# A change to a kernel

A Trainium2 kernel in Tile for eight cores. Each change is traced through the code before it is run; then its result is given, and at the end why.

## The inputs

From the reference program:

~~~python
D_MODEL = 1024
BATCH = 1
SEQ = 512
DEPTH = 2
LRU_WIDTH = D_MODEL // 2
LRU_BLOCKS = 8
LRU_BLOCK = LRU_WIDTH // LRU_BLOCKS
CONV_WIDTH = 4
LRU_C = 8.0
RET_HEADS = 8
RET_DIM = 64
RET_WIDTH = RET_HEADS * RET_DIM
RET_CHUNK = 128
RET_THETA = 10000.0
AB_IN = 2 * LRU_WIDTH + 4 * RET_WIDTH
AB_OUT = LRU_WIDTH + RET_WIDTH
NSA_HEADS = 16
NSA_KV_GROUPS = 4
NSA_HEAD_DIM = 64
NSA_REP = NSA_HEADS // NSA_KV_GROUPS
KV_WIDTH = NSA_KV_GROUPS * NSA_HEAD_DIM
CMP_LEN = 32
CMP_STRIDE = 16
SLC_LEN = 64
SLC_TOPK = 16
WINDOW = 512
NSA_QBLOCK = 32
ROPE_THETA = 500000.0
ROT_DIM = NSA_HEAD_DIM // 4
NSA_IN = NSA_HEADS * NSA_HEAD_DIM + 6 * KV_WIDTH + 3 * NSA_HEADS
FFN_HIDDEN = ((8 * D_MODEL // 3 + 255) // 256) * 256
EPS = 1e-6
NEG = -1e30
BIG = 1e30
N_EVEN = (DEPTH + 1) // 2
N_ODD = DEPTH // 2
kernel_name = 'hybrid_rglru_retention_nsa'
~~~

The reference program's inputs, by name, type and shape, before any split over the cores:

~~~text
x: bfloat16 [1, 512, 1024]
attn_norm: bfloat16 [2, 1024]
ab_w_in: bfloat16 [1, 1024, 3072]
conv_w: bfloat16 [1, 4, 512]
conv_b: bfloat16 [1, 512]
gate_a_w: bfloat16 [1, 8, 64, 64]
gate_a_b: bfloat16 [1, 512]
gate_x_w: bfloat16 [1, 8, 64, 64]
gate_x_b: bfloat16 [1, 512]
lru_lambda: bfloat16 [1, 512]
ab_w_out: bfloat16 [1, 1024, 1024]
nsa_w_in: bfloat16 [1, 1024, 2608]
cmp_pe_k: bfloat16 [1, 32, 64]
cmp_k_w1: bfloat16 [1, 2048, 64]
cmp_k_w2: bfloat16 [1, 64, 64]
cmp_pe_v: bfloat16 [1, 32, 64]
cmp_v_w1: bfloat16 [1, 2048, 64]
cmp_v_w2: bfloat16 [1, 64, 64]
nsa_w_out: bfloat16 [1, 1024, 1024]
ffn_norm: bfloat16 [2, 1024]
ffn_w1: bfloat16 [2, 1024, 2816]
ffn_w3: bfloat16 [2, 1024, 2816]
ffn_w2: bfloat16 [2, 2816, 1024]
final_norm: bfloat16 [1024]
~~~

## The kernel

This version passes the check below.

~~~python
import math
import numpy as np
import ml_dtypes
import concourse.bass as bass
from concourse import mybir
BF = mybir.dt.bfloat16
F32 = mybir.dt.float32
AF = mybir.ActivationFunctionType
OP = mybir.AluOpType
AX = mybir.AxisListType
GROUP = [list(range(8))]
EPS = 1e-6
BIGNEG = -float(2.0 ** 100)
CORES = ("core_a", "core_b", "hbm")
def input_shard_spec():
    return {
        "x": (None, CORES, None),
        "conv_w": (None, None, CORES),
        "conv_b": (None, CORES),
        "gate_a_w": (None, CORES, None, None),
        "gate_a_b": (None, CORES),
        "gate_x_w": (None, CORES, None, None),
        "gate_x_b": (None, CORES),
        "lru_lambda": (None, CORES),
        "ffn_w1": (None, None, CORES),
        "ffn_w3": (None, None, CORES),
    }
def _bf(a):
    return np.ascontiguousarray(a).astype(ml_dtypes.bfloat16)
def _tables():
    t = {}
    t["ident"] = np.eye(128)
    k = np.arange(128)[:, None]
    q = np.arange(128)[None, :]
    t["mask"] = np.where(q <= k, 0.0, BIGNEG)
    pos = np.arange(512)
    end = np.arange(31) * 16 + 31
    mc = np.where(end[None, :] <= pos[:, None], 0.0, BIGNEG)
    t["maskc"] = mc.reshape(4, 128, 31).transpose(1, 0, 2).reshape(128, 124)
    inv = 10000.0 ** (-np.arange(0, 64, 2) / 64.0)
    ang = (pos[:, None] * inv).T
    c = np.concatenate([np.cos(ang), np.cos(ang)], 0)
    s = np.concatenate([np.sin(ang), np.sin(ang)], 0)
    t["rcos"] = np.concatenate([c, c * 0.125], 0)
    t["rsin"] = np.concatenate([s, s * 0.125], 0)
    p = np.zeros((128, 128))
    for b in (0, 64):
        for d in range(32):
            p[b + d + 32, b + d] = -1.0
            p[b + d, b + d + 32] = 1.0
    t["rperm"] = p
    inv = 500000.0 ** (-np.arange(0, 16, 2) / 16.0)
    ang = (pos[:, None] * inv).T
    c = np.concatenate([np.cos(ang), np.cos(ang), np.ones((48, 512))], 0)
    s = np.concatenate([np.sin(ang), np.sin(ang), np.zeros((48, 512))], 0)
    t["ncos"] = np.concatenate([c, c], 0)
    t["nsin"] = np.concatenate([s, s], 0)
    p = np.zeros((128, 128))
    for b in (0, 64):
        for d in range(8):
            p[b + d + 8, b + d] = -1.0
            p[b + d, b + d + 8] = 1.0
    t["nperm"] = p
    q31 = np.ones((128, 1))
    q31[:31] = 0.0
    t["q31"] = np.repeat(q31, 2, 1)
    names = ["ident", "rcos", "rsin", "rperm", "ncos", "nsin", "nperm", "mask", "maskc", "q31"]
    cols, off = {}, 0
    for n in names:
        cols[n] = (off, t[n].shape[1])
        off += t[n].shape[1]
    big = np.concatenate([t[n] for n in names], 1)
    dec = np.zeros((8, 128, 512))
    for h in range(8):
        lg = math.log1p(-(2.0 ** (-5.0 - h)))
        d = np.arange(512)[None, :] - np.arange(128)[:, None]
        dec[h] = np.where(d >= 0, np.exp(np.maximum(d, 0) * lg), 0.0)
    return cols, _bf(big), _bf(dec.reshape(8 * 128, 512))
def kernel(tc, ins, outs):
    nc = tc.nc
    cols, big_np, dec_np = _tables()
    big_d = nc.inline_tensor(big_np, name="const_tables")
    dec_d = nc.inline_tensor(dec_np, name="const_decay")
    nbig = big_np.shape[1]
    out = outs[0]
    def gate(dma, after):
        tc.add_manual_dep(dma.ins, after.ins.name,
                          mybir.DependencyInfo(mybir.DependencyClass.Sync, mybir.DependencyReason.DATA),
                          reason="pace weight loads")
    from contextlib import ExitStack
    with ExitStack() as st:
        W = st.enter_context(tc.sbuf_pool(name="weights", bufs=1))
        T = st.enter_context(tc.sbuf_pool(name="work", bufs=1))
        T2 = st.enter_context(tc.sbuf_pool(name="work2", bufs=2))
        st.enter_context(tc.manual_schedule(engines={mybir.EngineType.Activation, mybir.EngineType.SP, mybir.EngineType.DVE, mybir.EngineType.PE}))
        pid = nc.sync.partition_id()
        xm = T.tile([64, 1024], BF, name="xm")
        nc.sync.dma_start(out=xm[:], in_=ins["x"][0])
        gain_r = W.tile([40, 128], BF, name="gain_r")
        nc.scalar.dma_start(out=gain_r[0:16], in_=ins["attn_norm"].rearrange("l (k p) -> (l k) p", p=128))
        big = W.tile([128, nbig], BF, name="big")
        nc.sync.dma_start(out=big[:, 0:128], in_=big_d[:, 0:128])
        nab = cols["rperm"][0] + 128
        def tab(n):
            o, w = cols[n]
            return big[:, o:o + w]
        ident = tab("ident")
        small = W.tile([128, 16], BF, name="small")
        nc.vector.memset(small[:], 0.0)
        gw = W.tile([128, 128], BF, name="gw")
        nc.vector.memset(gw[:], 0.0)
        nc.scalar.dma_start(out=small[64:128, 6:7], in_=ins["lru_lambda"].rearrange("o c -> c o"), allow_slow_non_contiguous=True)
        wab = W.tile([128, 8, 384], BF, name="wab")
        dec = W.tile([128, 512], BF, name="dec")
        pe_r = W.tile([32, 128], BF, name="pe_r")
        order = [1, 0, 2, 3, 5, 4]
        def load_wab(i):
            eng, p_ = nc.sync, pid
            return eng.dma_start(
                out=wab[:, :, i * 64:(i + 1) * 64],
                in_=ins["ab_w_in"][0, :, bass.ds(p_ * 64 + order[i] * 512, 64)].rearrange("(k p) c -> p k c", p=128))
        for i in range(4):
            load_wab(i)
        nc.scalar.dma_start(out=small[0:64, 0:4], in_=ins["conv_w"][0].rearrange("k c -> c k"), allow_slow_non_contiguous=True)
        nc.scalar.dma_start(out=small[0:64, 4:5], in_=ins["conv_b"].rearrange("o c -> c o"), allow_slow_non_contiguous=True)
        nc.sync.dma_start(out=gw[0:64, 64:128], in_=ins["gate_a_w"][0, 0])
        nc.sync.dma_start(out=gw[0:64, 0:64], in_=ins["gate_x_w"][0, 0])
        nc.sync.dma_start(out=small[64:128, 5:6], in_=ins["gate_a_b"].rearrange("o c -> c o"), allow_slow_non_contiguous=True)
        nc.sync.dma_start(out=small[0:64, 5:6], in_=ins["gate_x_b"].rearrange("o c -> c o"), allow_slow_non_contiguous=True)
        def load_late():
            r = [nc.sync.dma_start(out=big[:, 128:nab], in_=big_d[:, 128:nab]), load_wab(5), load_wab(4)]
            r.append(nc.sync.dma_start(out=dec[:], in_=dec_d[bass.ds(pid * 128, 128), :]))
            nc.sync.dma_start(out=gain_r[16:32], in_=ins["ffn_norm"].rearrange("l (k p) -> (l k) p", p=128))
            nc.sync.dma_start(out=gain_r[32:40], in_=ins["final_norm"].rearrange("(k p) -> k p", p=128))
            nc.sync.dma_start(out=pe_r[:, 0:64], in_=ins["cmp_pe_k"][0])
            nc.sync.dma_start(out=pe_r[:, 64:128], in_=ins["cmp_pe_v"][0])
            return r
        ones = W.tile([128, 128], BF, name="ones")
        nc.vector.memset(ones[:], 1.0)
        avg = W.tile([128, 128], BF, name="avg")
        nc.vector.memset(avg[:], 1.0 / 1024)
        ones_f = W.tile([128, 1], F32, name="ones_f")
        nc.vector.memset(ones_f[:], 1.0)
        eps = W.tile([128, 1], F32, name="eps")
        nc.vector.memset(eps[:], EPS)
        avgf = W.tile([128, 1], F32, name="avgf")
        nc.vector.memset(avgf[:], 1.0 / 128)
        avg64 = W.tile([128, 128], BF, name="avg64")
        nc.vector.memset(avg64[:], 1.0 / 64)
        wos, w1, w3 = {}, {}, {}
        w2 = W.tile([128, 8, 3, 1024], BF, name="w2")
        w2s = [w2, w2]
        wn = W.tile([128, 8, 518], BF, name="wn")
        c1 = W.tile([128, 32, 128], BF, name="c1")
        c2k = W.tile([128, 128], BF, name="c2k")
        nc.vector.memset(c1[:], 0.0)
        nc.vector.memset(c2k[:], 0.0)
        c2v = W.tile([128, 64], BF, name="c2v")
        nc.vector.memset(c2v[:], 0.0)
        hid2 = W.tile([128, 8, 64], BF, name="hid2")
        nc.gpsimd.memset(hid2[:], 0.0)
        def load_wo():
            r = []
            wo = wos[0] = W.tile([128, 8, 1024], BF, tag="wo", name="wo")
            for q in range(4):
                for half in range(2):
                    r.append(nc.sync.dma_start(
                        out=wo[half * 64:half * 64 + 64, 2 * q:2 * q + 2],
                        in_=ins["ab_w_out"][0, half * 512 + q * 128:half * 512 + q * 128 + 128, :].rearrange("(r p) n -> p r n", p=64)))
            return r
        def load_w13(l):
            w1[l] = W.tile([128, 8, 352], BF, tag="w1", name="w1")
            w3[l] = W.tile([128, 8, 352], BF, tag="w3", name="w3")
            return [nc.sync.dma_start(out=w[l][:, 4 * h:4 * h + 4], in_=ins[n][l, 512 * h:512 * h + 512].rearrange("(k p) f -> p k f", p=128))
                    for h in range(2) for w, n in ((w1, "ffn_w1"), (w3, "ffn_w3"))]
        def load_w2(l, j, lo=0, hi=8):
            kk = 96 if j == 2 else 128
            return [nc.sync.dma_start(out=w2s[l][0:kk, c, j], in_=ins["ffn_w2"][l, c * 352 + j * 128:c * 352 + j * 128 + kk, :]) for c in range(lo, hi)]
        src_n = ins["nsa_w_in"][0]
        def re_n(a):
            return a.rearrange("(k p) c -> p k c", p=128)
        def load_wn(js):
            r = []
            g64 = (pid // 2) * 64
            for i, j in ((128, 2), (192, 4), (256, 0), (320, 1), (384, 3), (448, 5)):
                if i in js:
                    r.append(nc.sync.dma_start(out=wn[:, :, i:i + 64], in_=re_n(src_n[:, bass.ds(g64 + (1024 + j * 256), 64)])))
            return r
        def load_wq():
            return [nc.sync.dma_start(out=wn[:, :, 0:128], in_=re_n(src_n[:, bass.ds(pid * 128, 128)])),
                    nc.sync.dma_start(out=wn[:, :, 512:518], in_=re_n(src_n[:, bass.ds(pid * 6 + 2560, 6)]), allow_slow_non_contiguous=True)]
        ntr = cols["mask"][0]
        def load_ntab(i):
            a, b = ((nab, ntr), (ntr, nbig))[i]
            return [nc.sync.dma_start(out=big[:, a:b], in_=big_d[:, a:b])]
        def load_cmp():
            r = []
            for h in range(2):
                r.append(nc.sync.dma_start(out=c1[0:64, 16 * h:16 * h + 16, 0:64], in_=ins["cmp_k_w1"][0, 1024 * h:1024 * h + 1024].rearrange("(l d) e -> d l e", d=64)))
                r.append(nc.sync.dma_start(out=c1[64:128, 16 * h:16 * h + 16, 64:128], in_=ins["cmp_v_w1"][0, 1024 * h:1024 * h + 1024].rearrange("(l d) e -> d l e", d=64)))
            r.append(nc.sync.dma_start(out=c2k[0:64, 0:64], in_=ins["cmp_k_w2"][0]))
            r.append(nc.sync.dma_start(out=c2v[64:128, :], in_=ins["cmp_v_w2"][0]))
            return r
        def load_wno():
            wno = wos[1] = W.tile([128, 8, 1024], BF, tag="wo", name="wno")
            return [nc.sync.dma_start(out=wno[:, 2 * i:2 * i + 2], in_=ins["nsa_w_out"][0, 256 * i:256 * i + 256].rearrange("(r p) n -> p r n", p=128)) for i in range(4)]
        def paced(mm, load):
            for d in load():
                gate(d, mm)
        def prime(func):
            d = T2.tile([1, 1], F32, tag="prime", name="prime")
            nc.scalar.activation(d[:], ones_f[0:1], func)
        def load_wno():
            wno = wos[1] = W.tile([128, 8, 1024], BF, tag="wo", name="wno")
            return [nc.sync.dma_start(out=wno[:, 4 * i:4 * i + 4], in_=ins["nsa_w_out"][0, 512 * i:512 * i + 512].rearrange("(r p) n -> p r n", p=128)) for i in range(2)]
        qq = W.tile([128, 2, 512], BF, name="qq")
        kk = W.tile([128, 2, 512], BF, name="kk")
        kvc = W.tile([128, 512], BF, name="kvc")
        va = W.tile([128, 4, 2, 65], BF, name="va")
        kcp = W.tile([128, 128], BF, name="kcp")
        ge = W.tile([128, 128], BF, name="ge")
        vca = W.tile([128, 65], BF, name="vca")
        gt = W.tile([128, 4, 6], F32, name="gt")
        for t in (qq, kk):
            nc.gpsimd.memset(t[64:128], 0.0)
        pc = W.tile([128, 8, 128], BF, name="pc")
        nc.gpsimd.memset(pc[:], 0.0)
        nc.gpsimd.memset(kcp[:], 0.0)
        nc.gpsimd.memset(ge[:], 0.0)
        nc.gpsimd.memset(vca[:], 0.0)
        nc.gpsimd.memset(vca[0:31, 64:65], 1.0)
        nc.gpsimd.memset(va[:], 1.0)
        hT = T.tile([128, 8, 64], F32, name="hT")
        gT = W.tile([128, 40], F32, name="gT")
        def bcast_t(ap):
            return ap.unsqueeze(2).to_broadcast([128, 8, 64])
        def bcast_k(ap):
            return ap.unsqueeze(1).to_broadcast([128, 8, 64])
        last = {}
        def warm(P, src, n):
            ps = P.tile([128, 512], F32, tag="m", bufs=4, name="warm")
            for i in range(n):
                mm = nc.tensor.matmul(ps[:, 0:src.shape[-1]], ident, src, start=True, stop=True)
            return mm
        class Exchange:
            def __init__(self, gi=None, extra=()):
                self.extra = list(extra)
                self.dsts = []
                if gi is not None:
                    self.dsts = [T.tile([128, 2, 8, 64], BF, tag=f"hall{i}", bufs=2, name=f"hall{i}") for i in range(4)]
                    self.dsts.append(T.tile([128, 8, 64], F32, tag="rall", bufs=2, name="rall"))
                    if gi < 2:
                        self.dsts.append(T.tile([128, 8], F32, tag="rtall", bufs=2, name="rtall"))
                self.all = self.dsts + self.extra
                self.incs = {}
                self.cm = tc.collective(replica_groups=GROUP, shared_outs=[t[:] for t in self.all], sems=len(self.all) + 1)
                self.sent = []
                self.cc = self.cm.__enter__()
            def send(self, dst, src, pattern, repeat=True, view=None, own=False):
                i = [d is dst for d in self.all].index(True)
                kw = {"repeat" if repeat else "rearrange": pattern}
                if own:
                    kw["local_sem"] = self.cc.sems[len(self.all)]
                    self.sent.append(src)
                self.incs[i] = self.cc.remote_dma_broadcast_einops(dst[:] if view is None else view, src, remote_sem=self.cc.sems[i], **kw)
            def wait(self, dst):
                i = [d is dst for d in self.all].index(True)
                self.cc.wait_inc(self.cc.sems[i], self.incs[i], acquire=[dst[:]])
            def close(self):
                if self.sent:
                    n = nc.gpsimd.remote_dma_broadcast_local_sem_inc * len(self.sent)
                    self.cc.wait_inc(self.cc.sems[len(self.all)], n, acquire_for_writing=self.sent, block_collective=True)
                self.cm.__exit__(None, None, None)
        def gather(P, gi, produce, late=None, early=None, ex=None):
            ex = ex or Exchange(gi)
            hall, rall = ex.dsts[:4], ex.dsts[4]
            rtall = ex.dsts[5] if gi < 2 else None
            ps = None
            sqs = []
            def stat(q):
                nonlocal ps
                if q == 0:
                    ps = P.tile([128, 65], F32, tag="S", bufs=4, name="nrm")
                for k in range(2):
                    nc.tensor.matmul(ps[:, 0:64], avg[:], sqs[q][:, k], start=(q == 0 and k == 0), stop=(q == 3 and k == 1), skip_group_check=True)
                if gi < 2:
                    for t in range(2):
                        for k in range(2):
                            nc.tensor.matmul(ps[t * 64:t * 64 + 64, 64:65], sqs[q][:, k], avg[:, 0:1], start=False, stop=(q == 3 and k == 1), skip_group_check=True)
            for q in range(4):
                a, b = 2 * q, 2 * q + 2
                O = produce(q)
                if q:
                    stat(q - 1)
                if gi == 0:
                    nc.vector.tensor_copy(hT[:, a:b], O)
                else:
                    nc.vector.tensor_tensor(hT[:, a:b], hT[:, a:b], O, OP.add)
                hb = T.tile([128, 2, 64], BF, tag=f"hb{q}", name=f"hb{q}")
                nc.vector.tensor_tensor(hb[:], hT[:, a:b], gT[:, gi * 8 + a:gi * 8 + b].unsqueeze(2).to_broadcast([128, 2, 64]), OP.mult)
                ex.send(hall[q], hb[:], "R p k f -> S p k R f", own=True)
                sq = T.tile([128, 2, 64], BF, tag=f"sq{q}", name=f"sq{q}")
                nc.scalar.activation(sq[:], hT[:, a:b], AF.Square)
                sqs.append(sq)
            stat(3)
            ex.wait(hall[0])
            if early:
                early(hall)
            w = 65 if gi < 2 else 64
            rstd = T.tile([128, 65], F32, tag="rstd", name="rstd")
            rec = nc.scalar.activation(rstd[:, 0:w], ps[:, 0:w], AF.Abs_reciprocal_sqrt, bias=eps[:])
            if late and gi:
                paced(rec, late)
            ex.send(rall, rstd[:, 0:64], "R p f -> S p R f")
            if gi < 2:
                ex.send(rtall, rstd[:, 64:65], "R p f -> S p R f", view=rtall[:].unsqueeze(2))
            if gi == 0:
                paced(warm(P, hb[:].rearrange("p k t -> p (k t)"), 14), late)
            for t in ex.dsts[1:]:
                ex.wait(t)
            ex.close()
            last["rt"] = rtall
            return hall, rall[:].rearrange("p a b -> p (a b)")
        def hk(hall, k):
            return hall[k // 2][:, k % 2]
        def tok_scale():
            rt = T.tile([128, 4], F32, tag="rt", bufs=2, name="rt")
            for i in range(2):
                nc.vector.tensor_copy(rt[i * 64:i * 64 + 64], last["rt"][i * 64:i * 64 + 64, i::2])
            return rt
        def alltoall(ex, dst, src):
            ex.send(dst, src[:], "R p S f -> S p R f", False)
            ex.wait(dst)
        class Ffn:
            chunks = ((0, 128), (1, 128), (2, 96))
            def __init__(self, P, l):
                self.P, self.l, self.AB = P, l, {}
            def mms(self, hall, j, ks):
                if j not in self.AB:
                    self.AB[j] = [self.P.tile([128, 512], F32, tag="m", bufs=4, name=n) for n in "AB"]
                m = self.chunks[j][1]
                for ps, w in zip(self.AB[j], (w1[self.l], w3[self.l])):
                    for k in ks:
                        nc.tensor.matmul(ps[0:m, :], w[:, k, j * 128:j * 128 + m], hk(hall, k), start=(k == 0), stop=(k == 7))
            def early(self, hall):
                self.mms(hall, 0, range(2))
                self.mms(hall, 1, range(2))
        def ffn(P, f, hall, rall, pace={}, nxt=None):
            l = f.l
            prime(AF.Silu)
            hrs = [T.tile([128, 8, 64], BF, tag=f"hr{j}", bufs=2, name=f"hr{j}") for j in range(3)]
            ex = Exchange(nxt, hrs)
            for j, m in f.chunks:
                f.mms(hall, j, range(2, 8) if j < 2 else range(8))
                A, B = f.AB[j]
                s1 = T2.tile([128, 512], F32, tag="s1", name="s1")
                nc.vector.tensor_tensor(s1[0:m], A[0:m, :], rall[0:m], OP.mult)
                s2 = T2.tile([128, 512], F32, tag="silu", name="silu")
                nc.scalar.activation(s2[0:m], s1[0:m], AF.Silu)
                nc.vector.tensor_tensor(s2[0:m], s2[0:m], rall[0:m], OP.mult)
                hid = hid2 if j == 2 else T.tile([128, 8, 64], BF, tag=f"hid{j}", name=f"hid{j}")
                op = nc.vector.tensor_tensor(hid[0:m].rearrange("p s t -> p (s t)"), s2[0:m], B[0:m, :], OP.mult)
                if ("hid", j) in pace:
                    paced(op, pace["hid", j])
                ex.send(hrs[j], hid[:], "R p S f -> S p R f", False)
            prime(AF.Abs_reciprocal_sqrt)
            for j in range(3):
                ex.wait(hrs[j])
            if nxt is None:
                ex.close()
            O = quarters(P)
            def mm2(j, kk, ms):
                for m in ms:
                    for c in range(8):
                        mm = nc.tensor.matmul(O[m // 2][:, m % 2], w2s[l][0:kk, c, j, m * 128:m * 128 + 128], hrs[j][0:kk, c],
                                              start=(j == 0 and c == 0 and m % 2 == 0), stop=(j == 2 and c == 7), skip_group_check=True)
            def produce(q):
                if q == 0:
                    mm2(0, 128, range(8))
                    mm2(1, 128, range(8))
                mm2(2, 96, range(2 * q, 2 * q + 2))
                return O[q][:]
            return produce, ex
        def quarters(P):
            return [P.tile([128, 2, 64], F32, tag="S", bufs=4, name=f"O{i}") for i in range(3)] + [
                P.tile([128, 2, 64], F32, tag="S", bufs=4, name="O3")]
        def out_proj(P, recv, w, load=None):
            O = quarters(P)
            def produce(q):
                for m in range(2 * q, 2 * q + 2):
                    for c in range(8):
                        nc.tensor.matmul(O[m // 2][:, m % 2], w[:, c, m * 128:m * 128 + 128], recv[:, c, :], start=(c == 0), stop=(c == 7))
                return O[q][:]
            return produce
        prime(AF.Abs_reciprocal_sqrt)
        with tc.psum_pool(name="p0", bufs=1) as P:
            gp = P.tile([128, 40], BF, tag="m", bufs=4, name="gp")
            nc.tensor.transpose(gp[:, 0:16], gain_r[0:16], ident[0:16, 0:16])
            nc.vector.tensor_copy(gT[:, 0:16], gp[:, 0:16])
            def produce(q):
                xT = P.tile([128, 2, 64], BF, tag="m", bufs=4, name=f"xT{q}")
                for k in range(2):
                    nc.tensor.transpose(xT[:, k], xm[:, (2 * q + k) * 128:(2 * q + k) * 128 + 128], ident[0:64, 0:64])
                return xT[:]
            hall, rall = gather(P, 0, produce, lambda: load_late() + load_wo() + load_w13(0) + load_w2(0, 0, 0, 5))
        sm = W.tile([128, 12], F32, name="sm")
        lam = slice(64, 128)
        nlam, alam, e1, l1, sp, cneg, cpos = (sm[lam, i:i + 1] for i in range(7))
        hb = sm[:, 7:8]
        sf = W.tile([128, 16], F32, name="sf")
        nc.vector.tensor_copy(sf[:], small[:])
        nc.vector.tensor_scalar(hb, sf[:, 5:6], 0.5, None, OP.mult)
        nc.vector.tensor_scalar(nlam, small[lam, 6:7], -1.0, None, OP.mult)
        nc.vector.tensor_tensor(alam, nlam, small[lam, 6:7], OP.min)
        nc.vector.tensor_scalar(sp, nlam, 0.0, None, OP.max)
        nc.scalar.activation(e1, alam, AF.Exp)
        nc.scalar.activation(l1, e1, AF.Ln, bias=1.0)
        prime(AF.Exp)
        dg = W.tile([128, 4, 128], BF, name="dg")
        for k in range(4):
            nc.gpsimd.tensor_scalar(dg[:, k], ident, sf[:, k:k + 1], None, OP.mult)
        abr = T.tile([128, 8, 64], BF, tag="rcv", name="rcv")
        ex = Exchange(2, [abr])
        with tc.psum_pool(name="pab", bufs=1) as P, tc.sbuf_pool(name="ab", bufs=1) as B:
            xyp = B.tile([128, 516], BF, name="xyp")
            nc.gpsimd.memset(xyp[:, 0:3], 0.0)
            xc = B.tile([128, 512], BF, name="xc")
            nc.gpsimd.memset(xc[:], 0.0)
            pA = P.tile([128, 512], F32, name="pA")
            pB = P.tile([128, 512], F32, name="pB")
            pC = P.tile([128, 512], F32, name="pC")
            pV = P.tile([128, 4, 64], F32, name="pV")
            def proj(i, ps, ks=range(8)):
                for k in ks:
                    nc.tensor.matmul(ps[:], wab[:, k, i * 128:i * 128 + 128], hk(hall, k), start=(k == 0), stop=(k == 7))
            sr = B.tile([128, 512], F32, name="sr")
            nc.gpsimd.tensor_tensor(sr[:], tab("rsin"), rall, OP.mult)
            proj(0, pA, range(2))
            proj(1, pB, range(2))
            proj(0, pA, range(2, 8))
            nc.vector.tensor_tensor(xyp[:, 3:515], pA[:], rall, OP.mult)
            gz = B.tile([128, 512], F32, name="gz")[64:128]
            yb = xyp[64:128, 3:515]
            nc.gpsimd.tensor_tensor(gz[:], yb, yb, OP.mult)
            nc.gpsimd.tensor_scalar(gz[:], gz[:], 0.044715, 1.0, OP.mult, OP.add)
            nc.gpsimd.tensor_tensor(gz[:], gz[:], yb, OP.mult)
            cr = B.tile([128, 512], F32, name="cr")
            nc.vector.tensor_tensor(cr[:], tab("rcos"), rall, OP.mult)
            proj(1, pB, range(2, 8))
            t1 = B.tile([128, 512], BF, name="t1")
            nc.vector.tensor_tensor(t1[:], pB[:], cr[:], OP.mult)
            t2 = B.tile([128, 512], BF, name="t2")
            nc.vector.tensor_tensor(t2[:], pB[:], sr[:], OP.mult)
            wvm = W.tile([128, 8], F32, name="wvm")
            nc.vector.tensor_reduce(wvm[:], wab[:, :, 320:384], AX.X, OP.add)
            nc.vector.tensor_scalar(wvm[:], wvm[:], 1.0 / 64, None, OP.mult)
            wv = W.tile([128, 8, 64], BF, name="wv")
            nc.gpsimd.tensor_tensor(wv[:], wab[:, :, 320:384], wvm[:].unsqueeze(2).to_broadcast([128, 8, 64]), OP.subtract)
            pD = P.tile([128, 512], F32, tag="s2", name="pD")
            for k in range(4):
                nc.tensor.matmul(pD[:], dg[:, k], xyp[:, k:k + 512], start=(k == 0), stop=(k == 3))
            nc.scalar.activation(xc[0:64], pD[0:64, :], AF.Identity, bias=sf[0:64, 4:5])
            proj(2, pC, range(4))
            pG = P.tile([128, 512], F32, tag="s2", name="pG")
            nc.tensor.matmul(pG[:], gw[:], xc[:], start=True, stop=True)
            nc.vector.tensor_tensor(sp, sp, l1, OP.add)
            nc.vector.tensor_scalar(cneg, sp, -4.0, None, OP.mult)
            nc.vector.tensor_scalar(cpos, sp, 2.0, None, OP.mult)
            rt = tok_scale()
            proj(2, pC, range(4, 8))
            pR = P.tile([128, 512], F32, tag="s0", name="pR")
            nc.tensor.matmul(pR[:], ident, t1[:], start=True, stop=False)
            nc.tensor.matmul(pR[:], tab("rperm"), t2[:], start=False, stop=True)
            th = B.tile([128, 512], F32, name="th")
            nc.scalar.activation(th[:], pG[:], AF.Tanh, bias=hb, scale=0.5)
            qr = B.tile([64, 512], BF, name="qr")
            kr = B.tile([64, 512], BF, name="kr")
            gs = B.tile([64, 512], F32, name="gs")
            tt = B.tile([128, 512], F32, name="tt")[64:128]
            ix = B.tile([64, 512], F32, name="ix")
            n1 = B.tile([64, 512], F32, name="n1")
            thg = B.tile([64, 512], F32, name="thg")
            aa = B.tile([64, 512], F32, name="aa")
            nc.scalar.activation(tt[:], th[64:128], AF.Tanh, bias=cpos, scale=cpos)
            nc.scalar.activation(aa[:], th[64:128], AF.Exp, bias=cneg, scale=cneg)
            nc.vector.scalar_tensor_tensor(ix[:], th[0:64], 1.0, xc[0:64], OP.add, OP.mult)
            nc.vector.tensor_copy(kr[:], pR[64:128, :])
            nc.scalar.activation(qr[:], pR[0:64, :], AF.Copy)
            nc.vector.tensor_tensor(gs[:], pC[0:64, :], rall[0:64], OP.mult)
            nc.vector.tensor_scalar(tt[:], tt[:], 1e-24, None, OP.max)
            nc.vector.tensor_tensor(ix[:], ix[:], tt[:], OP.mult)
            nc.scalar.activation(gz[:], gz[:], AF.Tanh, scale=math.sqrt(2.0 / math.pi))
            nc.scalar.activation(thg[:], gs[:], AF.Tanh, scale=0.5)
            prime(AF.Abs_reciprocal_sqrt)
            nc.scalar.activation(n1[:], tt[:], AF.Abs_reciprocal_sqrt, scale=16.0)
            gel = B.tile([64, 512], BF, name="gel")
            nc.vector.scalar_tensor_tensor(gel[:], gz[:], 1.0, yb, OP.add, OP.mult)
            pO = P.tile([128, 4, 64], F32, name="pO")
            vb = B.tile([128, 4, 64], BF, name="vb")
            sds = []
            for J in range(4):
                n = 512 - 128 * J
                if J == 2:
                    for b in range(4):
                        for k in range(8):
                            nc.tensor.matmul(pV[:, b], hk(hall, k)[:, 2 * b:2 * b + 2, :].rearrange("p a t -> p (a t)"), wv[:, k], start=(k == 0), stop=(k == 7))
                pS = P.tile([128, 512], F32, tag=f"s{(J + 1) % 3}", name="pS")
                nc.tensor.matmul(pS[:, 0:n], kr[:, J * 128:J * 128 + 128], qr[:, J * 128:512], start=True, stop=True)
                sd = B.tile([128, n], BF, name=f"sd{J}")
                nc.vector.tensor_tensor(sd[:, 0:n], pS[:, 0:n], dec[:, 0:n], OP.mult)
                sds.append(sd)
            nc.vector.tensor_tensor(vb[:], pV[:], rt[:].unsqueeze(2).to_broadcast([128, 4, 64]), OP.mult)
            for I in range(4):
                for J in range(I + 1):
                    nc.tensor.matmul(pO[:, I], sds[J][:, (I - J) * 128:(I - J) * 128 + 128], vb[:, J], start=(J == 0), stop=(J == I))
            osq = B.tile([128, 4, 64], F32, name="osq")
            nc.scalar.activation(osq[:], pO[:], AF.Square)
            sg = thg
            nc.gpsimd.tensor_scalar(sg[:], thg[:], 0.5, 0.5, OP.mult, OP.add)
            nc.gpsimd.tensor_tensor(sg[:], sg[:], gs[:], OP.mult)
            hh = B.tile([64, 512], F32, name="hh")
            nc.vector.scalar_tensor_tensor(n1[:], aa[:], 1.0, n1[:], OP.add, OP.mult)
            nc.vector.tensor_tensor(ix[:], ix[:], n1[:], OP.mult)
            gv = B.tile([128, 4], F32, name="gv")
            nc.vector.tensor_reduce(gv[:], osq[:], AX.X, OP.add)
            nc.vector.tensor_tensor_scan(hh[:], aa[:], ix[:], 0.0, OP.mult, OP.add)
            nc.scalar.activation(gv[:], gv[:], AF.Abs_reciprocal_sqrt, bias=eps[:], scale=1.0 / 64)
            on = B.tile([128, 4, 64], BF, name="on")
            nc.vector.tensor_tensor(on[:], pO[:], gv[:].unsqueeze(2).to_broadcast([128, 4, 64]), OP.mult)
            pT = P.tile([64, 512], BF, tag="s2", name="pT")
            for b in range(4):
                nc.tensor.transpose(pT[:, b * 128:b * 128 + 128], on[:, b], ident)
            pW = P.tile([128, 512], F32, tag="s1", name="pW")
            for i in range(10):
                nc.tensor.matmul(pW[:, 0:256], ident, on[:].rearrange("p a b -> p (a b)"), start=True, stop=True)
            ab = B.tile([128, 8, 64], BF, name="ab")
            nc.vector.tensor_tensor(ab[0:64].rearrange("p a b -> p (a b)"), hh[:], gel[:], OP.mult)
            fin = nc.vector.tensor_tensor(ab[64:128].rearrange("p a b -> p (a b)"), pT[:], sg[:], OP.mult)
            paced(fin, lambda: load_w2(0, 0, 5, 8))
            alltoall(ex, abr, ab)
            gp2 = P.tile([128, 40], BF, tag="s0", name="gp2")
            nc.tensor.transpose(gp2[:], gain_r[:], ident[0:40, 0:40])
            nc.vector.tensor_copy(gT[:, 16:40], gp2[:, 16:40])
        P = st.enter_context(tc.psum_pool(name="main", bufs=1))
        f0 = Ffn(P, 0)
        hall, rall = gather(P, 2, out_proj(P, abr, wos[0]), lambda: load_w2(0, 1) + load_w2(0, 2, 0, 2), f0.early, ex)
        prod, ex = ffn(P, f0, hall, rall, {
            ("hid", 0): lambda: load_w2(0, 2, 2, 8),
            ("hid", 2): lambda: load_wq() + load_wn((128, 192)) + load_ntab(0) + load_ntab(1),
        }, nxt=1)
        def bank(n):
            return P.tile([128, 512], F32, tag="m", bufs=4, name=n)
        pnsa = {}
        def nproj(hall, n, ks):
            if n not in pnsa:
                pnsa[n] = bank(n)
            c = {"pQ": 0, "pK": 128, "pKV": 256}[n]
            for k in ks:
                nc.tensor.matmul(pnsa[n][:], wn[:, k, c:c + 128], hk(hall, k), start=(k == 0), stop=(k == 7))
        def nsa_early(hall):
            nproj(hall, "pQ", range(2))
            nproj(hall, "pK", range(2))
        hall, rall = gather(P, 1, prod, lambda: load_wn((256, 320)) + load_cmp() + load_wn((384, 448)) + load_wno() + load_w13(1) + load_w2(1, 0) + load_w2(1, 1, 0, 4), nsa_early, ex)
        prime(AF.Exp)
        orc = T.tile([128, 8, 64], BF, tag="rcv", name="rcv")
        ex = Exchange(3, [orc])
        with tc.sbuf_pool(name="nsa", bufs=1) as B:
            if True:
                cr = B.tile([128, 512], F32, name="ncr")
                nc.vector.tensor_tensor(cr[:], tab("ncos"), rall, OP.mult)
                sr = B.tile([128, 512], F32, name="nsr")
                nc.gpsimd.tensor_tensor(sr[:], tab("nsin"), rall, OP.mult)
                rt = tok_scale()
                rth = B.tile([128, 4], F32, name="rth")
                nc.vector.tensor_scalar(rth[:], rt[:], 0.5, None, OP.mult)
                pQ, pK = pnsa["pQ"], pnsa["pK"]
                def rot_mul(src):
                    a1 = B.tile([128, 512], BF, tag="a1", bufs=2, name="a1")
                    a2 = B.tile([128, 512], BF, tag="a2", bufs=2, name="a2")
                    nc.vector.tensor_tensor(a1[:], src[:], cr[:], OP.mult)
                    nc.vector.tensor_tensor(a2[:], src[:], sr[:], OP.mult)
                    return a1, a2
                def rot_add(a, dst, sc):
                    pp = P.tile([128, 512], F32, tag="S", bufs=4, name="rp")
                    nc.tensor.matmul(pp[:], ident, a[0][:], start=True, stop=False)
                    nc.tensor.matmul(pp[:], tab("nperm"), a[1][:], start=False, stop=True)
                    def evac(h):
                        nc.scalar.activation(dst[0:64, h], pp[64 * h:64 * h + 64, :], AF.Copy, scale=sc)
                    evac(0)
                    return evac
                nproj(hall, "pQ", range(2, 8))
                aq = rot_mul(pQ)
                nproj(hall, "pK", range(2, 8))
                ak = rot_mul(pK)
                pT = P.tile([128, 32], BF, tag="S", bufs=4, name="pT")
                nc.tensor.transpose(pT[:], pe_r[:], ident[0:32, 0:32])
                peT = B.tile([128, 32], BF, name="peT")
                nc.scalar.activation(peT[:], pT[:], AF.Copy)
                nproj(hall, "pKV", range(2))
                evq = rot_add(aq, qq, 0.125)
                nproj(hall, "pKV", range(2, 4))
                evk = rot_add(ak, kk, 1.0)
                evk(1)
                nproj(hall, "pKV", range(4, 8))
                pKV, pCb = pnsa["pKV"], bank("pCb")
                def comp_in():
                    nc.vector.tensor_tensor(kvc[:], pKV[:], rall, OP.mult)
                    evq(1)
                def values_in(b):
                    pv = P.tile([128, 134], F32, tag="S", bufs=4, name="pv")
                    for k in range(8):
                        nc.tensor.matmul(pv[:], hk(hall, k)[:, 2 * b:2 * b + 2, :].rearrange("p a t -> p (a t)"), wn[:, k, 384:518], start=(k == 0), stop=(k == 7))
                    nc.scalar.activation(va[:, b, :, 0:64], pv[:, 0:128].rearrange("p (a c) -> p a c", a=2), AF.Copy, scale=rt[:, b:b + 1])
                    nc.scalar.activation(gt[:, b], pv[:, 128:134], AF.Tanh, scale=rth[:, b:b + 1])
                    if b == 3:
                        nc.gpsimd.tensor_scalar(gt[:], gt[:], 0.5, 0.5, OP.mult, OP.add)
                        nc.gpsimd.tensor_tensor(gt[:, 0, 0:6:3], gt[:, 0, 0:6:3], tab("q31"), OP.mult)
                y, z, cb = (B.tile([128, w_], F32, name=n_) for n_, w_ in (("cy", 31), ("cz", 31), ("cb", 1)))
                k1, k2 = (B.tile([128, 31], BF, name=n_) for n_ in ("k1", "k2"))
                pCm, pKc, pVc, pKp, pBias = (pCb[:, a_:b_] for a_, b_ in ((0, 31), (64, 95), (128, 192), (192, 223), (256, 257)))
                def cmp_a():
                    for l in range(32):
                        nc.tensor.matmul(pCm, c1[:, l], kvc[:, l:l + 481:16], start=(l == 0), stop=(l == 31))
                def cmp_p():
                    for l in range(32):
                        nc.tensor.matmul(pBias, c1[:, l], peT[:, l:l + 1], start=(l == 0), stop=(l == 31))
                def cmp_b():
                    nc.vector.tensor_copy(cb[:], pBias)
                    nc.scalar.activation(y[:], pCm, AF.Identity, bias=cb[:])
                    nc.gpsimd.tensor_tensor(z[:], y[:], y[:], OP.mult)
                    nc.gpsimd.tensor_scalar(z[:], z[:], 0.044715, 1.0, OP.mult, OP.add)
                    nc.gpsimd.tensor_tensor(z[:], z[:], y[:], OP.mult)
                    nc.gpsimd.tensor_scalar(y[:], y[:], 0.5, None, OP.mult)
                def cmp_c():
                    nc.scalar.activation(z[:], z[:], AF.Tanh, scale=math.sqrt(2.0 / math.pi))
                    nc.gpsimd.tensor_scalar(z[:], z[:], 1.0, None, OP.add)
                    nc.gpsimd.tensor_tensor(ge[:, 0:31], z[:], y[:], OP.mult)
                def cmp_m():
                    nc.tensor.matmul(pKc, c2k[:], ge[:, 0:31], start=True, stop=True)
                    nc.tensor.matmul(pVc, ge[:], c2v[:], start=True, stop=True)
                def cmp_d():
                    nc.vector.tensor_tensor(k1[:], pKc, tab("ncos")[:, 31:512:16], OP.mult)
                    nc.vector.tensor_tensor(k2[:], pKc, tab("nsin")[:, 31:512:16], OP.mult)
                    nc.vector.tensor_copy(vca[:, 0:64], pVc)
                def cmp_n():
                    nc.tensor.matmul(pKp, ident, k1[:], start=True, stop=False)
                    nc.tensor.matmul(pKp, tab("nperm"), k2[:], start=False, stop=True)
                def cmp_e():
                    nc.vector.tensor_copy(kcp[:, 0:31], pKp)
                nmc = B.tile([128, 8], F32, name="nmc")
                ec = B.tile([128, 8, 31], F32, name="ec")
                ptc = B.tile([128, 8, 128], BF, name="ptc")
                cs = {}
                def cat_a():
                    pSc = cs["S"] = P.tile([128, 8, 31], F32, tag="S", bufs=4, name="pSc")
                    for h in range(2):
                        for I in range(4):
                            i = h * 4 + I
                            nc.tensor.matmul(pSc[:, i], qq[:, h, I * 128:I * 128 + 128], kcp[:, 0:31], start=True, stop=False)
                            nc.tensor.matmul(pSc[:, i], ident, tab("maskc")[:, I * 31:I * 31 + 31], start=False, stop=True)
                    nc.vector.tensor_reduce(nmc[:], pSc[:], AX.X, OP.max, negate=True)
                    nc.vector.tensor_tensor(ec[:], pSc[:], nmc[:].unsqueeze(2).to_broadcast([128, 8, 31]), OP.add)
                    nc.scalar.activation(pc[:, :, 0:31], ec[:], AF.Exp)
                def cat_b():
                    pTc = P.tile([128, 8, 128], BF, tag="S", bufs=4, name="pTc")
                    for i in range(8):
                        nc.tensor.transpose(pTc[:, i], pc[:, i], ident)
                    nc.scalar.activation(ptc[:, 0:4], pTc[:, 0:4], AF.Copy)
                    nc.vector.tensor_copy(ptc[:, 4:8], pTc[:, 4:8])
                def cat_c():
                    for h in range(2):
                        for I in range(4):
                            nc.tensor.matmul(acc_at(I, h * 3), ptc[:, h * 4 + I], vca[:], start=True, stop=True)
                acc = [None] * 4
                def acc_at(I, i):
                    if acc[I] is None:
                        acc[I] = bank(f"acc{I}")
                    return acc[I][:, i * 65:i * 65 + 65]
                ps_, pts = {}, {}
                base = (0, 1, 3, 6)
                def score(u, I):
                    h, br = u // 2, u % 2
                    n = (I + 1) * 128
                    pS = P.tile([128, 512], F32, tag="S", bufs=4, name="pSx")
                    nc.tensor.matmul(pS[:, 0:n], qq[:, h, I * 128:I * 128 + 128], kk[:, br, 0:n], start=True, stop=False)
                    nc.tensor.matmul(pS[:, n - 128:n], ident, tab("mask"), start=False, stop=True)
                    nm = B.tile([128, 1], F32, tag="nm", bufs=8, name="nm")
                    nc.vector.tensor_reduce(nm[:], pS[:, 0:n], AX.X, OP.max, negate=True)
                    pb = ps_[u, I] = B.tile([128, n], BF, tag=f"pb{I}", bufs=2, name=f"pb{I}")
                    nc.scalar.activation(pb[:], pS[:, 0:n], AF.Exp, bias=nm[:])
                def turn(u, g):
                    if u not in pts:
                        pts[u] = B.tile([128, 10, 128], BF, tag="pt", bufs=3, name="pt")
                    blocks = [(I, J) for I in ((0, 1), (2,), (3,))[g] for J in range(I + 1)]
                    pt = P.tile([128, 4, 128], BF, tag="S", bufs=4, name="turned")
                    for i, (I, J) in enumerate(blocks):
                        nc.tensor.transpose(pt[:, i], ps_[u, I][:, J * 128:J * 128 + 128], ident)
                    n, o = len(blocks), base[blocks[0][0]]
                    if g < 2:
                        nc.vector.tensor_copy(pts[u][:, o:o + n], pt[:, 0:n])
                    else:
                        nc.scalar.activation(pts[u][:, o:o + n], pt[:, 0:n], AF.Copy)
                def value(u, I):
                    h, br = u // 2, u % 2
                    for J in range(I + 1):
                        nc.tensor.matmul(acc_at(I, h * 3 + 1 + br), pts[u][:, base[I] + J], va[:, J, br], start=(J == 0), stop=(J == I))
                plan = {}
                def at(step, f, *args):
                    plan.setdefault(step, []).append(lambda: f(*args))
                for u in range(4):
                    for I in range(4):
                        at(4 * u + I, score, u, I)
                    for g, d in ((0, 4), (1, 5), (2, 6)) if u < 3 else ((0, 4), (1, 4), (2, 4)):
                        at(4 * u + d, turn, u, g)
                    for I, d in ((0, 6), (1, 6), (2, 7), (3, 8)) if u < 3 else ((0, 5), (1, 5), (2, 5), (3, 5)):
                        at(13 if I == 3 and u < 2 else 4 * u + d, value, u, I)
                for b in range(4):
                    at(b + 1, values_in, b)
                for i, f in ((0, comp_in), (1, cmp_p), (2, cmp_a), (4, cmp_b), (6, cmp_c), (8, cmp_m), (9, cmp_d), (11, cmp_n), (12, cmp_e), (13, cat_a), (15, cat_b), (16, cat_c)):
                    at(i, f)
                for step in sorted(plan):
                    for f in plan[step]:
                        f()
                oT = B.tile([128, 8, 64], BF, name="oT")
                rl = B.tile([128, 4, 6], F32, name="rl")
                for I in range(3):
                    nc.vector.reciprocal(rl[:, I], acc[I][:, 64:64 + 65 * 6:65])
                nc.vector.tensor_tensor(rl[:, 0:3], rl[:, 0:3], gt[:, 0:3], OP.mult)
                pW = P.tile([128, 512], F32, tag="S", bufs=4, name="pW")
                for i in range(4):
                    nc.tensor.matmul(pW[:], ident, pts[3][:, 6:10].rearrange("p a b -> p (a b)"), start=True, stop=True)
                for I in range(4):
                    if I == 2:
                        nc.vector.reciprocal(rl[:, 3], acc[3][:, 64:64 + 65 * 6:65])
                        nc.vector.tensor_tensor(rl[:, 3], rl[:, 3], gt[:, 3], OP.mult)
                    ot = B.tile([128, 3, 2, 64], BF, name=f"ot{I}")
                    nc.vector.tensor_tensor(ot[:].rearrange("p b h d -> p h b d"),
                                            acc[I][:, 0:390].rearrange("p (h b d) -> p h b d", h=2, b=3)[:, :, :, 0:64],
                                            rl[:, I].rearrange("p (h b) -> p h b", h=2).unsqueeze(3).to_broadcast([128, 2, 3, 64]), OP.mult)
                    pOT = P.tile([128, 128], F32, tag="S", bufs=4, name="pOT")
                    for b in range(3):
                        nc.tensor.matmul(pOT[:], ot[:, b].rearrange("p h d -> p (h d)"), ident, start=(b == 0), stop=(b == 2))
                    for i in range(0 if I < 3 else 6):
                        nc.tensor.matmul(pW[:, 0:384], ident, ot[:].rearrange("p b h d -> p (b h d)"), start=True, stop=True)
                    nc.scalar.activation(oT[:, 2 * I:2 * I + 2].rearrange("p a b -> p (a b)"), pOT[:], AF.Copy)
                prime(AF.Abs_reciprocal_sqrt)
                alltoall(ex, orc, oT)
        f1 = Ffn(P, 1)
        hall, rall = gather(P, 3, out_proj(P, orc, wos[1]), lambda: load_w2(1, 1, 4, 8) + load_w2(1, 2), f1.early, ex)
        if True:
            prod, _ = ffn(P, f1, hall, rall)
            pF = P.tile([128, 4, 128], BF, tag="m", bufs=4, name="pF")
            sqs, hgs = [], []
            Os = [prod(q) for q in range(4)]
            for q in range(4):
                a, b = 2 * q, 2 * q + 2
                nc.vector.tensor_tensor(hT[:, a:b], hT[:, a:b], Os[q], OP.add)
                if q == 0:
                    ps = P.tile([128, 1], F32, tag="S", bufs=4, name="nrm")
                sq = T.tile([128, 2, 64], BF, tag=f"sq{q}", name=f"sq{q}")
                nc.scalar.activation(sq[:], hT[:, a:b], AF.Square)
                hg = T.tile([128, 2, 64], BF, tag=f"hb{q}", name=f"hb{q}")
                nc.gpsimd.tensor_tensor(hg[:], hT[:, a:b], gT[:, 32 + a:32 + b].unsqueeze(2).to_broadcast([128, 2, 64]), OP.mult)
                hf = q // 2
                for t in range(2):
                    for k in range(2):
                        nc.tensor.matmul(ps[t * 64:t * 64 + 64], sq[:, k], avg[:, 0:1], start=(q == 0 and k == 0), stop=(q == 3 and k == 1), skip_group_check=True)
                for k in range(2):
                    nc.tensor.transpose(pF[hf * 64:hf * 64 + 64, 2 * (q % 2) + k], hg[:, k], ident)
            rstd = T.tile([128, 1], F32, name="rstdf")
            nc.scalar.activation(rstd[:], ps[:], AF.Abs_reciprocal_sqrt, bias=eps[:])
            ofs = [T.tile([128, 256], BF, name=f"of{i}") for i in range(2)]
            oalls = [T.tile([128, 8, 256], BF, name=f"oall{i}") for i in range(2)]
            with tc.collective(replica_groups=GROUP, shared_outs=[t[:] for t in oalls], sems=2) as cc:
                incs = []
                for i in range(2):
                    nc.vector.tensor_scalar(ofs[i][:], pF[:, 2 * i:2 * i + 2].rearrange("p a b -> p (a b)"), rstd[:], None, OP.mult)
                    incs.append(cc.remote_dma_broadcast_einops(oalls[i][:], ofs[i][:], remote_sem=cc.sems[i], repeat="R p f -> S p R f"))
                for i in range(2):
                    cc.wait_inc(cc.sems[i], incs[i], acquire=[oalls[i][:]])
            for i in range(2):
                for hf in range(2):
                    eng = nc.sync if hf == 0 else nc.scalar
                    eng.dma_start(out=out[0, :, hf * 512 + i * 256:hf * 512 + i * 256 + 256].rearrange("(r t) c -> t r c", t=64),
                                  in_=oalls[i][hf * 64:hf * 64 + 64])
~~~

## The check

Each version is built for the chip and then run in the instruction-level simulator with its race detector on. The run must end, and the outputs must be finite and agree with the reference within bounds. A version can fail by a data race, a semaphore race, a deadlock, NaN or inf, wrong values, a read of memory that it has not written, or a refusal by the build. The simulator fills memory that was never written with NaN and refuses most reads of bytes that still belong to an earlier tile. Tile gives a tile its slot at its first write; tiles of one tag take their slots in the order in which the code first writes them, while other ready work may be reordered; a deadlock over slots is found when the kernel is built. The race detector takes semaphore waits and drains, with what follows from them, as order. Queue order serves between TensorE's matmuls and transposes, except in the row-tile case below; on another engine it does not order a compute instruction's write after an earlier compute instruction's read, whatever the distance. It also counts as data races, when nothing orders them, two engines on one PSUM bank and 32-partition quadrant, reads included; two matmuls from different row tiles of one tiling mode into one bank and quadrant; and two Pool instructions in which different Q7 cores both read or both write the same 16 partitions, the cores being counted from each operand's start partition. A wait on an engine's compute instruction covers its earlier compute instructions. Most reads of SBUF or PSUM bytes last written under another tensor's name are refused, padding included.

## Change 1, to the kernel above

~~~diff
--- before.py
+++ after.py
@@ -315,7 +315,7 @@
             if gi < 2:
                 ex.send(rtall, rstd[:, 64:65], "R p f -> S p R f", view=rtall[:].unsqueeze(2))
             if gi == 0:
-                paced(warm(P, hb[:].rearrange("p k t -> p (k t)"), 14), late)
+                warm(P, hb[:].rearrange("p k t -> p (k t)"), 14)
             for t in ex.dsts[1:]:
                 ex.wait(t)
             ex.close()
@@ -402,7 +402,7 @@
                 for k in range(2):
                     nc.tensor.transpose(xT[:, k], xm[:, (2 * q + k) * 128:(2 * q + k) * 128 + 128], ident[0:64, 0:64])
                 return xT[:]
-            hall, rall = gather(P, 0, produce, lambda: load_late() + load_wo() + load_w13(0) + load_w2(0, 0, 0, 5))
+            hall, rall = gather(P, 0, produce)
         sm = W.tile([128, 12], F32, name="sm")
         lam = slice(64, 128)
         nlam, alam, e1, l1, sp, cneg, cpos = (sm[lam, i:i + 1] for i in range(7))
@@ -432,12 +432,12 @@
             pV = P.tile([128, 4, 64], F32, name="pV")
             def proj(i, ps, ks=range(8)):
                 for k in ks:
-                    nc.tensor.matmul(ps[:], wab[:, k, i * 128:i * 128 + 128], hk(hall, k), start=(k == 0), stop=(k == 7))
+                    mm = nc.tensor.matmul(ps[:], wab[:, k, i * 128:i * 128 + 128], hk(hall, k), start=(k == 0), stop=(k == 7))
+                return mm
             sr = B.tile([128, 512], F32, name="sr")
             nc.gpsimd.tensor_tensor(sr[:], tab("rsin"), rall, OP.mult)
-            proj(0, pA, range(2))
-            proj(1, pB, range(2))
-            proj(0, pA, range(2, 8))
+            paced(proj(0, pA, range(1)), lambda: load_late() + load_wo() + load_w13(0) + load_w2(0, 0, 0, 5))
+            proj(0, pA, range(1, 8))
             nc.vector.tensor_tensor(xyp[:, 3:515], pA[:], rall, OP.mult)
             gz = B.tile([128, 512], F32, name="gz")[64:128]
             yb = xyp[64:128, 3:515]
@@ -446,7 +446,7 @@
             nc.gpsimd.tensor_tensor(gz[:], gz[:], yb, OP.mult)
             cr = B.tile([128, 512], F32, name="cr")
             nc.vector.tensor_tensor(cr[:], tab("rcos"), rall, OP.mult)
-            proj(1, pB, range(2, 8))
+            proj(1, pB)
             t1 = B.tile([128, 512], BF, name="t1")
             nc.vector.tensor_tensor(t1[:], pB[:], cr[:], OP.mult)
             t2 = B.tile([128, 512], BF, name="t2")
@@ -476,7 +476,7 @@
             qr = B.tile([64, 512], BF, name="qr")
             kr = B.tile([64, 512], BF, name="kr")
             gs = B.tile([64, 512], F32, name="gs")
-            tt = B.tile([128, 512], F32, name="tt")[64:128]
+            tt = B.tile([64, 512], F32, name="tt")
             ix = B.tile([64, 512], F32, name="ix")
             n1 = B.tile([64, 512], F32, name="n1")
             thg = B.tile([64, 512], F32, name="thg")
@@ -487,14 +487,15 @@
             nc.vector.tensor_copy(kr[:], pR[64:128, :])
             nc.scalar.activation(qr[:], pR[0:64, :], AF.Copy)
             nc.vector.tensor_tensor(gs[:], pC[0:64, :], rall[0:64], OP.mult)
-            nc.vector.tensor_scalar(tt[:], tt[:], 1e-24, None, OP.max)
-            nc.vector.tensor_tensor(ix[:], ix[:], tt[:], OP.mult)
+            nc.gpsimd.tensor_scalar(tt[:], tt[:], 1e-24, None, OP.max)
+            nc.gpsimd.tensor_tensor(ix[:], ix[:], tt[:], OP.mult)
             nc.scalar.activation(gz[:], gz[:], AF.Tanh, scale=math.sqrt(2.0 / math.pi))
             nc.scalar.activation(thg[:], gs[:], AF.Tanh, scale=0.5)
             prime(AF.Abs_reciprocal_sqrt)
             nc.scalar.activation(n1[:], tt[:], AF.Abs_reciprocal_sqrt, scale=16.0)
             gel = B.tile([64, 512], BF, name="gel")
-            nc.vector.scalar_tensor_tensor(gel[:], gz[:], 1.0, yb, OP.add, OP.mult)
+            nc.gpsimd.tensor_scalar(gz[:], gz[:], 1.0, None, OP.add)
+            nc.gpsimd.tensor_tensor(gel[:], gz[:], yb, OP.mult)
             pO = P.tile([128, 4, 64], F32, name="pO")
             vb = B.tile([128, 4, 64], BF, name="vb")
             sds = []
@@ -513,6 +514,9 @@
             for I in range(4):
                 for J in range(I + 1):
                     nc.tensor.matmul(pO[:, I], sds[J][:, (I - J) * 128:(I - J) * 128 + 128], vb[:, J], start=(J == 0), stop=(J == I))
+            pW = P.tile([128, 512], F32, tag="s1", name="pW")
+            for i in range(4):
+                nc.tensor.matmul(pW[:], ident, sds[0][:], start=True, stop=True)
             osq = B.tile([128, 4, 64], F32, name="osq")
             nc.scalar.activation(osq[:], pO[:], AF.Square)
             sg = thg
@@ -530,7 +534,6 @@
             pT = P.tile([64, 512], BF, tag="s2", name="pT")
             for b in range(4):
                 nc.tensor.transpose(pT[:, b * 128:b * 128 + 128], on[:, b], ident)
-            pW = P.tile([128, 512], F32, tag="s1", name="pW")
             for i in range(10):
                 nc.tensor.matmul(pW[:, 0:256], ident, on[:].rearrange("p a b -> p (a b)"), start=True, stop=True)
             ab = B.tile([128, 8, 64], BF, name="ab")
~~~

### Trace

1. The hunks, in order.
   - Hunk 1 (`gather`, gi 0): `paced(warm(...), late)` becomes a bare `warm(...)`, so no loads are issued there.
   - Hunk 2: `gather(P, 0, produce)` loses its `late` lambda.
   - Hunk 3: `proj` returns its last matmul. The loads `load_late() + load_wo() + load_w13(0) + load_w2(0, 0, 0, 5)` are gated on `proj(0, pA, range(1))`, after the Pool multiply into `sr`. Bank `pA` is now filled with k 0, then 1 to 7.
   - Hunk 4: `proj(1, pB)` runs whole, later.
   - Hunk 5: `tt` moves from partitions 64:128 to 0:64.
   - Hunk 6: the max on `tt`, the product into `ix`, and `gel` move from DVE to Pool, with `gel` in two instructions.
   - Hunks 7 and 8: `pW` (tag `s1`) is made earlier and takes four more matmuls on `sds[0]`.

2. Hunks 1 and 2, the Python side. With `late=None`, `if late and gi` is false, and the gi 0 branch calls only `warm`, whose result is dropped. Neither `gather` nor anything else calls `paced(..., None)`. No wait on a received tile goes with the removed call; the gate only delayed the loads. The remaining question is whether every reader of the moved loads still comes after them.

3. Bytes moved by the loads. `load_late` writes `big[:, 128:nab]`, `wab` columns 320:384 (i = 5) and 256:320 (i = 4), `dec`, `gain_r[16:40]` and `pe_r`. The other loaders write `wo`, `w1`, `w3` and part of `w2`. The table order is ident, rcos, rsin, rperm. Their widths are 128, 512, 512 and 128. So ident is 0:128, rcos 128:640, rsin 640:1152, rperm 1152:1280, and `nab = cols["rperm"][0] + 128 = 1280`. The only earlier load of `big` is `big[:, 0:128]`, which is ident alone.

4. Readers against the new position, in code order after `gather` returns:
   - `dg` uses `ident`, columns 0:128, which is loaded.
   - `nc.gpsimd.tensor_tensor(sr[:], tab("rsin"), rall, OP.mult)` reads `big[:, 640:1152]`.
   - Then comes `paced(proj(0, pA, range(1)), lambda: load_late() + ...)`, which issues `nc.sync.dma_start(out=big[:, 128:nab], ...)`.

   Could some earlier line have written columns 640:1152? The setup DMA covers 0:128. `load_ntab(0)` and `load_ntab(1)` start at `nab` = 1280 or above and run much later. No memset touches `big`. So in the order in which the code writes them, the read of rsin precedes its only write.

5. Could the scheduler put the load ahead of the read? Dependencies are tracked from the order in which accesses are traced. A read traced before a write to the same bytes gives a write-after-read edge, so the DMA must wait for the Pool multiply. Reordering of ready work cannot reverse that. The multiply needs only `rall`, which `ex.wait` has acquired, and a slot for `big`, which exists since the ident load. It therefore runs on bytes 1280 to 2303 of each partition of `big` that no instruction has written. The memory holds the fill, NaN. This is certain on every schedule.

6. Where the NaN goes. `sr` feeds `nc.vector.tensor_tensor(t2[:], pB[:], sr[:], OP.mult)`, then `pR` through rperm, then `qr` and `kr`. The bad read itself comes first; NaN values would follow from it.

7. The other readers of the moved loads. `cr` reads `tab("rcos")` after the `paced` line, so it follows its write. `wvm` and `wv` read `wab[:, :, 320:384]` later, as do `proj(2, ...)` on 256:384, rperm at `pR`, and `dec` in the J loop. `gain_r[16:40]` is read at `gp2` and `pe_r` in the attention part. `proj(0)` and `proj(1)` read `wab` 0:256, loaded by `load_wab(0..3)` at the start. All of these close; only rsin is out of order.

8. Deadlock over the gate. The DMA waits on the k = 0 matmul, which needs `wab` 0:128, `hk(hall, 0)` and bank `pA`, none of which depends on the gated loads. No cycle appears.

9. Accumulation in `pA` and `pB`. `pA` gets start at k 0 and stop at k 7, with k 1 to 7 between. `pB` is now done in one pass, 0 to 7. They are separate tiles and therefore separate banks; both are complete before the DVE reads. This closes.

10. `tt` at 0:64. The Tanh reads `th[64:128]` with `cpos` on 64:128 and writes 0:64. The adjoining `aa` has exactly that form, with `cneg` on 64:128. `n1` now reads `tt` at the same partitions it writes. No address beyond row 63 is used, so this closes.

11. The Pool instructions. All operands are SBUF; the Trainium skill's PSUM page bars only PSUM from GpSimd. For `tt` and `ix`, every operand starts at 0, so core k handles the same 16 partitions in both instructions. For `gel`, `gz` and `yb` start at 64 in the new add, in the product and in the earlier gelu steps, giving one core mapping on those bytes. `gel` itself is written once, from partition 0, and read by DVE. The Pool memset of `xyp[:, 0:3]` touches columns outside `yb`'s 3:515. ACT's Tanh on `gz` stands between and is a tracked cross-engine dependency. Values agree: (tanh + 1) times `yb`.

12. `pW`. Tags for J = 0 to 3 are s1, s2, s0, s1, so `pW` takes s1 after the J = 3 score has been read by its DVE multiply. `sds[0]` is 128 by 512, matching `pW[:]`. `pT` then takes s2. Nothing reads `pW`. PSUM tiles stay at pA, pB, pC, pV, pO, s0, s1 and s2, which is eight banks.

13. Weighing. The one fault is the multiply into `sr`, which reads the rsin table before the load that the diff has moved below it. It is met on every schedule, early in the first layer. The forecast is a read of memory never written; NaN downstream is the consequence and the nearest alternative label.

Verdict before the run: it reads memory that it has not written, or goes out of bounds (chance of passing: 3 in 100).

### Result

The version read memory that it had not written, or went out of bounds.

~~~text
concourse.bass_interp.WorkerFailure: Worker process crashed during simulation: 1 (exit code 1), 3 (exit code 1), 5 (exit code 1), 7 (exit code 1), 8 (exit code 1)
Worker 1 raised RuntimeError: Attempt to read data for sbuf tensor big_111 (id: 8) accessed memory that's uninitialized
(The other workers' errors are in this exception's `raised`, and on stderr.)
~~~

## Trying a fix

Steps 3 to 5 hold. Worker 1's "uninitialized" read of `big_111` is `tab("rsin")`, columns 640:1152 of `big`, read for `sr` above the moved `load_late()`. The repair must put that multiply below the `paced` line; the load keeps its new gate.

~~~diff
--- before.py
+++ after.py
@@ -436,6 +436,6 @@
                 return mm
             sr = B.tile([128, 512], F32, name="sr")
+            paced(proj(0, pA, range(1)), lambda: load_late() + load_wo() + load_w13(0) + load_w2(0, 0, 0, 5))
             nc.gpsimd.tensor_tensor(sr[:], tab("rsin"), rall, OP.mult)
-            paced(proj(0, pA, range(1)), lambda: load_late() + load_wo() + load_w13(0) + load_w2(0, 0, 0, 5))
             proj(0, pA, range(1, 8))
             nc.vector.tensor_tensor(xyp[:, 3:515], pA[:], rall, OP.mult)
~~~

The multiply becomes a tracked read after the write of columns 128:1280, and the gate needs only the first matmul, so no cycle forms. No tile or semaphore is added. The other moved tables already have their readers below the loads. What remains is a fault the early crash hid, such as the Pool instructions on `gz` and `gel`, whose start partitions differ, or the earlier `pW`. Both look ordered, so passing is likely. Chance of passing: 84 in 100.

The patched version passed the check.

The run confirms that tracing the load before the `sr` multiply ends the unwritten read; the patched version was not run on a chip. The patch cures the fault and adds no order beyond the one needed. It keeps every part of the change and gives up only the multiply's freedom to run before the table load. The printed code shows no other place to mend. The Pool moves and the earlier `pW` passed together, so no run tested either alone.

## Why change 1 failed

Tile takes dependencies from the order in which accesses are traced, so a read traced above its only write depends on no load. Before the change, `gather` traced the table load through `paced(warm(...), late)`, ahead of every reader of rsin; that protected the multiply.

A chip would be harmed too: by the code's order, `sr` is computed from whatever SBUF held, and the rotated q and k come out wrong unless those bytes happened to hold the table already (not run).

The trace in hindsight. The forecast before the first run was right. Step 4 decided it, by listing the writers of `big` against its readers, with the offsets of step 3. Step 5 settled that reordering cannot rescue the read, because the edge runs from the read to the load.

The patched version keeps the other changes and ran clean in the simulator, so the doubts closed in steps 8 to 12, on the gate, `pB`, `tt`, the Pool instructions and `pW`, stay closed for this check. No second fault appeared.

To carry over. When a load is moved later in a Tile kernel, list every byte range it writes and check that each reader that relies on those bytes, on every engine, is still traced after it, including readers of a table that shares a tile with an early partial load.
